# A change to a kernel

A Trainium2 kernel in raw Bass for eight cores. Each change is traced through the code before it is run; then its result is given, and at the end why.

## The inputs

From the reference program:

~~~python
D_MODEL = 2048
BATCH = 32
SEQ = 256
DEPTH = 2
DEC_BATCH = 2
DEC_SEQ = 1024
GRID_W = 64
D_MIX = D_MODEL
D_A = D_MIX // 2
D_B = D_MIX // 4
D_C = D_MIX - D_A - D_B
LRU_BLOCKS = 8
LRU_BW = D_A // LRU_BLOCKS
LRU_C = 8.0
CONV_A_W = 4
FNET_GROUPS = 4
FNET_GW = D_B // FNET_GROUPS
CONV_C_W = 31
D_IN = 2 * D_A + D_B + 2 * D_C
D_FF = ((8 * D_MODEL + 3 * 256 - 1) // (3 * 256)) * 256
N_MOD = 6
EPS = 1e-6
def setup_inputs(seed: int = 0) -> dict:
    key = jax.random.key(seed)
    ks = jax.random.split(key, 32)
    f32 = jnp.float32
    def nrm(k, shape, scale):
        return jax.random.normal(k, shape, f32) * scale
    a0 = jax.random.uniform(ks[12], (DEPTH, 2, D_A), f32, minval=0.9, maxval=0.999)
    return {
        "x_prompt": nrm(ks[0], (BATCH, SEQ, D_MODEL), 1.0),
        "x_sample": nrm(ks[1], (DEC_BATCH, DEC_SEQ, D_MODEL), 1.0),
        "c": nrm(ks[2], (DEC_BATCH, D_MODEL), 1.0),
        "state_lru": nrm(ks[3], (DEC_BATCH, DEPTH, 2, D_A), 1.0),
        "c_ctx": nrm(ks[4], (D_MODEL,), 1.0),
        "w_mod": nrm(ks[5], (DEPTH, D_MODEL, N_MOD * D_MODEL), 0.5 * D_MODEL ** -0.5),
        "b_mod": nrm(ks[6], (DEPTH, N_MOD * D_MODEL), 0.02),
        "norm_mix": 1.0 + nrm(ks[7], (DEPTH, D_MODEL), 0.02),
        "norm_ffn": 1.0 + nrm(ks[8], (DEPTH, D_MODEL), 0.02),
        "w_in": nrm(ks[9], (DEPTH, D_MODEL, D_IN), D_MODEL ** -0.5),
        "conv_a_w": nrm(ks[10], (DEPTH, CONV_A_W, D_A), CONV_A_W ** -0.5),
        "conv_a_b": nrm(ks[11], (DEPTH, D_A), 0.02),
        "lru_wa": nrm(ks[13], (DEPTH, 2, LRU_BLOCKS, LRU_BW, LRU_BW), LRU_BW ** -0.5),
        "lru_ba": nrm(ks[14], (DEPTH, 2, D_A), 0.02),
        "lru_wx": nrm(ks[15], (DEPTH, 2, LRU_BLOCKS, LRU_BW, LRU_BW), LRU_BW ** -0.5),
        "lru_bx": nrm(ks[16], (DEPTH, 2, D_A), 0.02),
        "lru_lam": jnp.log(a0) - jnp.log1p(-a0),
        "conv_c_w": nrm(ks[17], (DEPTH, CONV_C_W, D_C), CONV_C_W ** -0.5),
        "conv_c_b": nrm(ks[18], (DEPTH, D_C), 0.02),
        "ln_c_g": 1.0 + nrm(ks[19], (DEPTH, D_C), 0.02),
        "ln_c_b": nrm(ks[20], (DEPTH, D_C), 0.02),
        "out_norm": 1.0 + nrm(ks[21], (DEPTH, D_MIX), 0.02),
        "w_out": nrm(ks[22], (DEPTH, D_MIX, D_MODEL), D_MIX ** -0.5),
        "w_gu": nrm(ks[23], (DEPTH, D_MODEL, 2 * D_FF), D_MODEL ** -0.5),
        "w_down": nrm(ks[24], (DEPTH, D_FF, D_MODEL), D_FF ** -0.5),
        "final_norm": 1.0 + nrm(ks[25], (D_MODEL,), 0.02),
    }
~~~

## The kernel

This version passes the check below. Parts that the changes do not touch are left out, as marked.

~~~python
import math
from contextlib import ExitStack
import numpy as np
import concourse.bass as bass
import concourse.mybir as mybir
from concourse.bass_utils import run_bass_kernel_spmd
F32 = mybir.dt.float32
BF16 = mybir.dt.bfloat16
AF = mybir.ActivationFunctionType
ALU = mybir.AluOpType
D = 2048
NT = 1280
SEG = 256
NSEG = 5
L = 2
D_A, D_B, D_C = 1024, 512, 512
D_IN = 3584
D_FF = 5632
NHT = D_FF // 128
EPS = 1e-6
CH = [(0, 512), (512, 512), (1024, 256)]
CHSEG = [(0, 2), (2, 2), (4, 1)]
CJ = [0, 0, 1]
BLK = 4096
XW, MW = 21790, 10240
FTO = [0, 1, 2, 3, 4, 5, 6, 7, 8, 9, 13, 14, 15, 10, 11, 12]
PV_LAYER = [("nm", 16), ("nf", 16), ("caw", 32), ("cab", 8), ("ba", 16), ("bx", 16), ("lam", 16),
            ("ccb", 4), ("lng", 4), ("lnb", 4), ("on", 16), ("bmod", 96)]
PV_OFF = {}
# ... lines 30 to 36 left out
NPV = _o
HEAD = 3
COLS = {"out1": 3072, "inB": 2048, "dgC": 31 * 128}
# ... lines 40 to 57 left out
def ffn_nk(q):
    return 8 if q < 5 else 4
def ffn_order(q):
    ts = [q * 8 + tl for tl in range(ffn_nk(q))]
    if q == 0:
        return [(t, c) for c in range(3) for t in ts[:HEAD]] + [(t, c) for t in ts[HEAD:] for c in range(3)]
    return [(t, c) for t in ts for c in range(3)]
FFN_ALL = [tc for q in range(6) for tc in ffn_order(q)]
def plan():
    ev = []
    def use(b, few):
        ev.append((b, True, few))
        ev.append((b, False, few))
# ... lines 71 to 112 left out
def slots(ev):
    ends = {b: i for i, (b, begins, few) in enumerate(ev) if not begins}
    free = [-1] * 5
    out = {}
    for i, (b, begins, few) in enumerate(ev):
        if begins:
            s = min(range(3 if few else 5), key=lambda j: (free[j], j))
            assert free[s] < i
            free[s] = ends[b]
            out[b] = s
    return out
def ffn_of(b):
    if b[0] == "mod":
        return 0 if b[1] or b[2] >= 40 else None
    return b[1] if b[0] in ("gu", "down", "down5") else None
class Sig:
    def __init__(self, sem, counts):
        self.sem, self.counts, self.n, self.known = sem, counts, 0, bool(counts)
    def inc(self, *key, by=1):
        self.n += by
        self.counts[key] = self.n
        return self.sem, by
    def at(self, *key):
        return self.sem, self.counts[key] if self.known else self.counts.get(key, 1)
SIGNALS = [
    "pv", "cv", "h0", "mk", "dsm", "id", "post", *("xin%d" % i for i in range(16)), *("w%d" % i for i in range(5)),
    "lw0", "lw1", "yout", "xst",
    "init", "scv", "mod", "modv", "amod", "lrup", "lrupd", "scth", "xpos",
    "sq", "cs", "rsq", "rec", "dgr", "bc", "rst", "nmt", "hb", "hbv",
    "xa", "xpad", "ph", "conv", "xcb", "gate", "th", "ex", "as2", "sqr", "ya", "gel", "u", "fix", "scan", "st",
    "hsum", "mA",
    "inb", "xbt", "y", "ycp", "p1", "mB",
    "incv", "tg", "glu", "vph", "cc", "vc", "vcb", "vs", "lnm", "lnq", "lnv", "ln", "mC",
    "msc", "op", "tp", "xup",
    "gu", "sil", "actb", "dn", "fin",
]
class Signals:
    def __init__(self, nc, es, counts):
        self.of = {n: Sig(es.enter_context(nc.semaphore("s_" + n)), counts.setdefault(n, {})) for n in SIGNALS}
    def __getitem__(self, n):
        return self.of[n]
def build_once(counts):
    nc = bass.Bass("TRN2", target_bir_lowering=False)
    events = plan()
    blocks = [b for b, begins, _ in events if begins]
    slot_of = slots(events)
    main = {b: i for i, b in enumerate(b for b in blocks if b[0] != "P")}
    nmain = len(main)
    dr = {}
    dr["xT"] = nc.dram_tensor("xT", [128, 16, NT], F32, kind="ExternalInput").ap()
    dr["post"] = nc.dram_tensor("post", [128, 640], F32, kind="ExternalInput").ap()
    dr["cv"] = nc.dram_tensor("cv", [128, 32], F32, kind="ExternalInput").ap()
    dr["h0"] = nc.dram_tensor("h0", [128, L * 2 * 8 * NSEG], F32, kind="ExternalInput").ap()
    dr["mask"] = nc.dram_tensor("mask", [128, 4], F32, kind="ExternalInput").ap()
    dr["pv"] = nc.dram_tensor("pv", [128, NPV], F32, kind="ExternalInput").ap()
    dr["ws"] = nc.dram_tensor("ws", [nmain, 128, BLK], F32, kind="ExternalInput").ap()
    dr["pstr"] = nc.dram_tensor("pstr", [4, 128, BLK], F32, kind="ExternalInput").ap()
    dr["id"] = nc.dram_tensor("id", [128, 128], F32, kind="ExternalInput").ap()
    dr["dsm"] = nc.dram_tensor("dsm", [128, 1280], F32, kind="ExternalInput").ap()
    dr["lruw"] = nc.dram_tensor("lruw", [L * 8, 128, 512], F32, kind="ExternalInput").ap()
    dr["yT"] = nc.dram_tensor("yT", [128, 16, NT], F32, kind="ExternalOutput").ap()
    dr["st"] = nc.dram_tensor("st", [128, L * 2 * 8 * NSEG], F32, kind="ExternalOutput").ap()
    dr["xs"] = nc.dram_tensor("xs", [128, 16, NT], F32).ap()
    with ExitStack() as es:
        def sb(name, shape, dt):
            return es.enter_context(nc.sbuf_tensor("sb_" + name, shape, dt))
# ... lines 179 to 192 left out
        cst = sb("cst", [128, 4], F32)
# ... lines 194 to 197 left out
        rstd = sb("rstd", [128, NT], F32)
# ... lines 199 to 201 left out
        ps = es.enter_context(nc.psum_tensor("ps", [128, 8, 512], F32))
        S = Signals(nc, es, counts)
        block = es.enter_context(nc.Block())
        def f32(reg, off, *shape):
            ap = reg[:, off:off + int(np.prod(shape))]
            return ap.rearrange("p (a b) -> p a b", a=shape[0], b=shape[1]) if len(shape) == 2 else ap
        def b16(reg, off, *shape):
            n = int(np.prod(shape))
            ap = reg[:, off:off + n // 2].bitcast(BF16)[:, 0:n]
            if len(shape) == 2:
                ap = ap.rearrange("p (a b) -> p a b", a=shape[0], b=shape[1])
            if len(shape) == 3:
                ap = ap.rearrange("p (a b c) -> p a b c", a=shape[0], b=shape[1], c=shape[2])
            return ap
# ... lines 216 to 236 left out
        MG = {"A": mA, "B": mB, "C": mC}
        GROUPS = {"A": (8, 0), "B": (4, 8), "C": (4, 12)}
        actb = b16(mr, 0, 8, NT)
        th = f32(mr, 5120, 2, 512)
        tmps = [f32(mr, 5120, 512), f32(mr, 5632, 512), rstd[:, 0:512], rstd[:, 512:1024]]
        dg = f32(xr, 20480, 512)
        def pvc(name, l, col):
            return pv[:, PV_OFF[(name, l)] + col:PV_OFF[(name, l)] + col + 1]
        def pvs(name, l, n):
            return pv[:, PV_OFF[(name, l)]:PV_OFF[(name, l)] + n]
        def modc(l, i, kt, j):
            return modv[:, l, i * 16 + kt, j:j + 1]
        def wblk(b, k):
            s, n = slot_of[b], COLS.get(b[0], BLK)
            ap = wr[:, s, 0:n] if s < 3 else b16(mr, 6144 + 2048 * (s - 3), BLK)[:, 0:n]
            return ap.rearrange("p (k n) -> p k n", k=k, n=n // k)
        def landed(b):
            return S["w%d" % slot_of[b]].at(*b)
# ... lines 255 to 277 left out
        bank_of = {}
        @block.sync
        def _(sp):
            sp.dma_start(out=cvt[:], in_=dr["cv"]).then_inc(*S["cv"].inc(by=16))
            sp.dma_start(out=pv[:], in_=dr["pv"]).then_inc(*S["pv"].inc(by=16))
            sp.dma_start(out=post, in_=dr["post"]).then_inc(*S["post"].inc(by=16))
            for kt in range(16):
                sp.dma_start(out=x[:, kt, :], in_=dr["xT"][:, kt, :]).then_inc(*S["xin%d" % kt].inc(0, by=16))
            sp.dma_start(out=h0t[:], in_=dr["h0"]).then_inc(*S["h0"].inc(by=16))
            sp.dma_start(out=maskt[:], in_=dr["mask"]).then_inc(*S["mk"].inc(by=16))
            for l in range(L):
                src = dr["xT"] if l == 0 else dr["xs"]
                sp.wait_ge(*S["mA"].at(l, 7))
                if l:
                    sp.wait_ge(*S["xst"].at(15, 2))
                for kt in (0, 1, 2, 3, 5, 6, 7, 8, 9):
                    sp.dma_start(out=x[:, kt, :], in_=src[:, kt, :]).then_inc(*S["xin%d" % kt].inc(1 + l, by=16))
                sp.wait_ge(*S["cs"].at(("A", l), 7))
                sp.dma_start(out=x[:, 4, :], in_=src[:, 4, :]).then_inc(*S["xin4"].inc(1 + l, by=16))
                sp.wait_ge(*S["glu"].at(l, 3, 2))
                for kt in (13, 14, 15):
                    sp.dma_start(out=x[:, kt, :], in_=src[:, kt, :]).then_inc(*S["xin%d" % kt].inc(1 + l, by=16))
                sp.wait_ge(*S["mC"].at(l, 1))
                for kt in (10, 11, 12):
                    sp.dma_start(out=x[:, kt, :], in_=src[:, kt, :]).then_inc(*S["xin%d" % kt].inc(1 + l, by=16))
                for c, (t0, W) in enumerate(CH):
                    for kt in range(16):
                        if l == 0:
                            sp.wait_ge(*S["xup"].at(0, "down5", c, kt))
                            sp.dma_start(out=dr["xs"][:, kt, t0:t0 + W],
                                         in_=x[:, kt, t0:t0 + W]).then_inc(*S["xst"].inc(kt, c, by=16))
                        else:
                            sp.wait_ge(*S["fin"].at(kt, c))
                            sp.dma_start(out=dr["yT"][:, kt, t0:t0 + W],
                                         in_=x[:, kt, t0:t0 + W]).then_inc(*S["yout"].inc(kt, c, by=16))
            sp.wait_ge(*S["st"].at(L - 1, 7, 1))
            sp.dma_start(out=dr["st"], in_=stout[:]).then_inc(*S["yout"].inc("st", by=16))
            sp.wait_ge(*S["yout"].at("st"))
        @block.gpsimd
        def _(pool):
            held, inm = {}, set()
            pool.dma_start(out=ident[:], in_=dr["id"]).then_inc(*S["id"].inc(by=16))
            pool.dma_start(out=dsm[:], in_=dr["dsm"]).then_inc(*S["dsm"].inc(by=16))
            for b in blocks:
                if b[0] == "inA":
                    l, n = b[1], b[2]
                    if l or n >= 2:
                        pn = 8 * l + n - 2
                        pool.wait_ge(*S["gate"].at(pn // 8, pn % 8, 5, 1))
                    pool.dma_start(out=lruwb[:, n % 2, :],
                                   in_=dr["lruw"][l * 8 + n]).then_inc(*S["lw%d" % (n % 2)].inc(l, n, by=16))
                s, n = slot_of[b], COLS.get(b[0], BLK)
                if s in held:
                    pool.wait_ge(*consumed(held[s]))
                if s >= 3 and ffn_of(b) is not None and (s, ffn_of(b)) not in inm:
                    inm.add((s, ffn_of(b)))
                    pool.wait_ge(*S["tp"].at(ffn_of(b), "outC", 2, 15))
                held[s] = b
                src = dr["pstr"][b[2]] if b[0] == "P" else dr["ws"][main[b]]
                pool.dma_start(out=wblk(b, n // 128 if n % 512 else 8),
                               in_=src[:, 0:n].rearrange("p (a b) -> p a b", a=n // 128 if n % 512 else 8,
                                                         b=128 if n % 512 else n // 8)).then_inc(*S["w%d" % s].inc(*b, by=16))
        @block.tensor
        def _(pe):
            RINGS = {"main": [0, 1, 2], "gate": [3, 4, 5, 6], "four": [0, 1, 2, 3], "b4": [4], "b5": [5], "b6": [6],
                     "seven": [0, 1, 2, 3, 4, 5, 6]}
            def take(ring, key, release):
                i = ring_at.get(ring, 0)
                ring_at[ring] = i + 1
                bk = RINGS[ring][i % len(RINGS[ring])]
                if owner[bk] is not None:
                    pe.wait_ge(*owner[bk])
                owner[bk] = release
                bank_of[key] = bk
                return bk
            def group(bank, W, pairs, col=0):
                out = ps[:, bank, col:col + W]
                for i, (lt, rh) in enumerate(pairs):
                    ins = pe.matmul(out, lt, rh, start=(i == 0), stop=(i == len(pairs) - 1))
                return ins
            def dense(bank, W, t0, bv, col, rhs, nk):
                return group(bank, W, [(bv[:, kt, col:col + 128], rhs[:, kt, t0:t0 + W]) for kt in range(nk)])
            def mods(l, *at):
                for ml, b in mods_after(l, at):
                    bv = wblk(("mod", ml, b), 16)
                    pe.wait_ge(*landed(("mod", ml, b)))
                    if (ml, b) == (0, 16):
# ... lines 365 to 375 left out
            def tok_sums(bk, col, src, first, last):
                nb = src.shape[1] // 128
                for i in range(nb):
                    ins = pe.matmul(ps[:, bk, col + 2 * i:col + 2 * i + 2], src[:, i * 128:(i + 1) * 128], ones[:, 0:2],
                                    start=first and i == 0, stop=last and i == nb - 1)
                return ins
            def norm_sums(tag, c, i):
                W = CH[c][1]
                if i == 0:
                    last = ("nm", "nf").index(tag[0]) if tag[0] != "fn" else None
                    take(("b4", "b5", "b6")[c], (tag, c),
                         S["fin"].at(15, c) if last is None else S["nmt"].at(tag[1], last, c, 15))
                pe.wait_ge(*S["sq"].at(tag, i, c))
                tok_sums(bank_of[(tag, c)], 0, sqb[:, (3 * i + c if tag == ("nm", 0) else i) % 2, 0:W], i == 0, i == 15).then_inc(*S["cs"].inc(tag, i, c))
            def spread(tag, c, bk):
                W = CH[c][1]
                pe.wait_ge(*S["dgr"].at(tag, c))
                pe.matmul(ps[:, bk, 0:W], onesf[:], dg[:, 0:W], start=True, stop=True).then_inc(*S["bc"].inc(tag, c))
            def norm_spread(tag, c):
                spread(tag, c, bank_of[(tag, c)])
            def group_spread(tag, c):
                spread(tag, c, take("b6", ("bc", tag, c), S["rst"].at(tag, c)))
            def group_sums(l, g, i):
                tag, nt = (g, l), GROUPS[g][0]
                if i == 0:
                    take("b4" if g == "B" else "b5", tag, S["rsq"].at(tag))
                pe.wait_ge(*S["sq"].at(tag, i))
                tok_sums(bank_of[tag], 0, sq2[:, i % 2, :], i == 0, i == nt - 1).then_inc(*S["cs"].inc(tag, i))
            def ln_sums(l, j, c):
                t0, W = CH[c]
                if j == 0 and c == 0:
                    take("b4", ("ln", l), S["lnv"].at(l))
                bk = bank_of[("ln", l)]
                pe.wait_ge(*S["vcb"].at(l, j, c))
                tok_sums(bk, t0 // 64, sqb[:, 0, 0:W], j == 0 and c == 0, False)
                pe.wait_ge(*S["sq"].at(("L", l), j, c))
                tok_sums(bk, 20 + t0 // 64, sqb[:, 1, 0:W], False, j == 3 and c == 2).then_inc(*S["vs"].inc(l, j, c))
            def c_sums(l, j, c):
                t0, W = CH[c]
                tag = ("C", l)
                if j == 0 and c == 0:
                    take("b5", tag, S["rsq"].at(tag))
                pe.wait_ge(*S["sq"].at(tag, j, c))
                tok_sums(bank_of[tag], t0 // 64, sqb[:, (3 * j + c) % 2, 0:W], j == 0 and c == 0,
                         j == 3 and c == 2).then_inc(*S["cs"].inc(tag, j, c))
            def xa(l, n, c):
                b = ("inA", l, n)
                t0, W = CH[c]
                if c == 0:
                    pe.wait_ge(*landed(b))
                if n == 0:
                    pe.wait_ge(*S["hb"].at(l, 0, c, 15))
                    if l == 0:
                        pe.wait_ge(*S["hbv"].at(c, 9))
                bk = take("main", ("xa", l, n, c), S["xpad"].at(l, n, c))
                dense(bk, W, t0, wblk(b, 16), 0, hb, 16).then_inc(*S["xa"].inc(l, n, c))
            def gates(l, n, p):
                lw = lruwb[:, n % 2, :].rearrange("p (g j) -> p g j", g=4, j=128)
                d, c = p // 3, p % 3
                t0, W = CH[c]
                if p == 0:
                    pe.wait_ge(*S["lw%d" % (n % 2)].at(l, n))
                    pe.wait_ge(*S["xcb"].at(l, n))
                for g in range(2):
                    bk = take("gate", ("gate", l, n, p, g), S["th"].at(l, n, p, g))
                    group(bk, W, [(lw[:, 2 * g + d, :], xcb[:, t0:t0 + W])]).then_inc(*S["gate"].inc(l, n, p, g))
            def ya(l, n, c):
                t0, W = CH[c]
                bk = take("main" if n else "gate", ("ya", l, n, c), S["gel"].at(l, n, c))
                dense(bk, W, t0, wblk(("inA", l, n), 16), 128, hb, 16).then_inc(*S["ya"].inc(l, n, c))
            def y_dft(l, tile, parts):
                for s in parts:
                    for st in (2 * s, 2 * s + 1):
                        if st in (0, 4, 8):
                            pe.wait_ge(*S["xbt"].at(l, tile, st // 4))
                        if st % 2 == 0:
                            bk = take("gate", ("y", l, tile, s), S["ycp"].at(l, tile, s))
                        ins = group(bk, 256, [(xbT[:, tile % 2, st * 128:(st + 1) * 128], ccsc)], col=256 * (st % 2))
                    ins.then_inc(*S["y"].inc(l, tile, s))
            def in_b(l, tile, c):
                t0, W = CH[c]
                b = ("inB", l, tile)
                if c == 0:
                    pe.wait_ge(*landed(b))
                bk = take("main", ("inb", l, tile, c), S["xbt"].at(l, tile, c))
                dense(bk, W, t0, wblk(b, 16), 0, hb, 16).then_inc(*S["inb"].inc(l, tile, c))
            def p_dft(l, h, tile):
                Y = Ys[tile]
# ... lines 464 to 598 left out
            def ffn(l):
                for q in range(6):
                    nk = ffn_nk(q)
                    for t, c in ffn_order(q):
                        t0, W = CH[c]
                        b = ("gu", l, t)
                        bv = wblk(b, 16)
                        if c == 0:
                            pe.wait_ge(*landed(b))
                        if t == 0:
                            pe.wait_ge(*S["hb"].at(l, 1, c, 15))
                        for h in range(2):
                            release = S["actb"].at(l, t, c) if h else S["sil"].at(l, t, c)
                            bk = take("seven", ("gu", l, t, c, h), release)
                            dense(bk, W, t0, bv, 128 * h, hb, 16).then_inc(*S["gu"].inc(l, t, c, h))
                        if c == 2:
                            mods(l, "F", t)
                    if q == 5:
                        return
                    for i in range(48):
                        r, fl, c = i // 12, i // 3 % 4, i % 3
                        t0, W = CH[c]
                        b = ("down", l, q, r)
                        if i % 12 == 0:
                            pe.wait_ge(*landed(b))
                        if i < 3:
                            pe.wait_ge(*S["actb"].at(l, q * 8 + nk - 1, c))
                        bk = take("seven", ("dn", l, q, i), S["xup"].at(l, ("F", q), i))
                        dense(bk, W, t0, wblk(b, 8), 128 * fl, actb, nk).then_inc(*S["dn"].inc(l, q, i))
            pe.wait_ge(*S["init"].at())
            pe.wait_ge(*S["scv"].at(2))
# ... lines 630 to 646 left out
        def _(act):
            def square(tag, i, c, k, src):
                W = CH[c][1]
                act.activation(out=sqb[:, k % 2, 0:W], in_=src, func=AF.Square, scale=1.0).then_inc(*S["sq"].inc(tag, i, c))
            def norm_square(tag, c, i):
                t0, W = CH[c]
                if c or i >= 2:
                    pk = 16 * c + i - 2
                    act.wait_ge(*S["cs"].at(tag, pk % 16, pk // 16))
                square(tag, i, c, i, x[:, i, t0:t0 + W])
            def root(tag, c, n):
                if c is None:
                    nb, key = 10, tag
                    act.wait_ge(*(S["cs"].at(tag, n - 1, 2) if tag[0] == "C" else S["cs"].at(tag, n - 1)))
                else:
                    nb, key = CH[c][1] // 128, (tag, c)
                    act.wait_ge(*S["cs"].at(tag, n - 1, c))
                act.activation(out=rt[:, c or 0, 0:nb], in_=ps[:, bank_of[key], 0:2 * nb:2], func=AF.Sqrt,
                               scale=1.0 / (n * 128),
                               bias=cst[:, 0:1]).then_inc(*(S["rsq"].inc(tag) if c is None else S["rsq"].inc(tag, c)))
            def spread_out(tag, c, to):
                t0, W = CH[c]
                act.wait_ge(*S["bc"].at(tag, c))
                act.activation(out=to[:, t0:t0 + W], in_=ps[:, bank_of[("bc", tag, c)], 0:W], func=AF.Copy,
                               scale=1.0).then_inc(*S["rst"].inc(tag, c))
            def shift(l, which, c):
                si = 0 if which == 0 else 3
                t0, W = CH[c]
                act.wait_ge(*S["modv"].at(l, which, 1))
                for kt in range(16):
                    act.wait_ge(*S["nmt"].at(l, which, c, kt))
                    act.activation(out=hb[:, kt, t0:t0 + W], in_=tmps[kt % 4][:, 0:W], func=AF.Identity, scale=1.0,
                                   bias=modc(l, si, kt, CJ[c])).then_inc(*S["hb"].inc(l, which, c, kt))
            def lru_params(l):
                act.activation(out=lrup[:, l, 2, :], in_=pvs("lam", l, 16), func=AF.Exp,
                               scale=-1.0).then_inc(*S["lrup"].inc(l, 0))
                act.wait_ge(*S["lrup"].at(l, 0))
                act.activation(out=lrup[:, l, 2, :], in_=lrup[:, l, 2, :], func=AF.Ln, scale=1.0,
                               bias=cst[:, 1:2]).then_inc(*S["lrup"].inc(l, 1))
            def xpad_in(l, n, c):
                t0, W = CH[c]
                g0, ng = CHSEG[c]
                act.wait_ge(*S["xa"].at(l, n, c))
                act.activation(out=xpads[n % 2][:, g0:g0 + ng, 2:258],
                               in_=ps[:, bank_of[("xa", l, n, c)], 0:W].rearrange("p (a b) -> p a b", a=ng, b=SEG),
                               func=AF.Copy, scale=1.0).then_inc(*S["xpad"].inc(l, n, c))
            def xcb_in(l, n):
                act.wait_ge(*S["conv"].at(l, n, 3))
                act.activation(out=xcb, in_=xcs[n % 2], func=AF.Copy, scale=1.0).then_inc(*S["xcb"].inc(l, n))
            def tanhs(l, n, p):
                d, c = p // 3, p % 3
                t0, W = CH[c]
                for g, to in enumerate((aset[n % 2][d], uset[n % 2][d])):
                    act.wait_ge(*S["gate"].at(l, n, p, g))
                    act.activation(out=to[:, t0:t0 + W], in_=ps[:, bank_of[("gate", l, n, p, g)], 0:W], func=AF.Tanh,
                                   scale=0.5, bias=lrup[:, l, g, d * 8 + n:d * 8 + n + 1]).then_inc(
                                       *S["th"].inc(l, n, p, g))
            def gelu(l, n, c):
                t0, W = CH[c]
                act.wait_ge(*S["ya"].at(l, n, c))
                act.activation(out=Gs[n % 2][:, t0:t0 + W], in_=ps[:, bank_of[("ya", l, n, c)], 0:W],
                               func=AF.Gelu_apprx_tanh, scale=1.0).then_inc(*S["gel"].inc(l, n, c))
            def exp_a(l, n, d):
                a = aset[n % 2][d]
                act.wait_ge(*S["th"].at(l, n, 3 * d + 2, 1))
                act.activation(out=a, in_=a, func=AF.Exp, scale=lrup[:, l, 2, d * 8 + n:d * 8 + n + 1],
                               bias=lrup[:, l, 2, d * 8 + n:d * 8 + n + 1]).then_inc(*S["ex"].inc(l, n, d))
            def square_a(l, n, d):
                act.wait_ge(*S["ex"].at(l, n, d))
                if l or n:
                    pn = 8 * l + n - 1
                    act.wait_ge(*S["u"].at(pn // 8, pn % 8, d, 0))
                act.activation(out=sr[d], in_=aset[n % 2][d], func=AF.Square, scale=1.0).then_inc(*S["as2"].inc(l, n, d))
            def root_a(l, n, d):
                act.wait_ge(*S["as2"].at(l, n, d))
                act.activation(out=sr[d], in_=sr[d], func=AF.Sqrt, scale=-1.0,
                               bias=cst[:, 1:2]).then_inc(*S["sqr"].inc(l, n, d))
            def stage_ab(l):
                act.wait_ge(*S["lrupd"].at(l, 4))
# ... lines 726 to 733 left out
                for n in range(8):
# ... lines 735 to 754 left out
                    if 1 <= n <= 4:
                        for s in range(5):
                            act.wait_ge(*S["y"].at(l, n - 1, s))
                            act.activation(out=Ys[n - 1][:, 2 * s:2 * s + 2, :],
                                           in_=ps[:, bank_of[("y", l, n - 1, s)], 0:512].rearrange(
                                               "p (a b) -> p a b", a=2, b=256),
                                           func=AF.Copy, scale=1.0).then_inc(*S["ycp"].inc(l, n - 1, s))
                    if n < 7:
                        xcb_in(l, n + 1)
            def glu_gate(l, j, c):
                t0, W = CH[c]
                act.wait_ge(*S["incv"].at(l, j, c, 1))
                if j:
                    act.wait_ge(*S["glu"].at(l, j - 1, c))
                act.activation(out=T1[:, t0:t0 + W], in_=ps[:, bank_of[("incv", l, j, c, 1)], 0:W], func=AF.Tanh,
                               scale=0.5).then_inc(*S["tg"].inc(l, j, c))
            def conv_out(l, j, c):
                t0, W = CH[c]
                act.wait_ge(*S["cc"].at(l, j, c))
                act.activation(out=vcs[j][:, t0:t0 + W], in_=ps[:, bank_of[("cc", l, j, c)], 0:W], func=AF.Identity,
                               scale=0.5, bias=pvc("ccb", l, j)).then_inc(*S["vc"].inc(l, j, c))
            def group_square(l, g, i):
                tag = (g, l)
                if i >= 2:
                    act.wait_ge(*S["cs"].at(tag, i - 2))
                elif g == "A":
                    act.wait_ge(*S["cs"].at(("B", l), i + 2))
                if g == "A":
                    act.wait_ge(*S["mA"].at(l, i))
                act.activation(out=sq2[:, i % 2, :], in_=MG[g][:, i, :], func=AF.Square,
                               scale=1.0).then_inc(*S["sq"].inc(tag, i))
            def stage_c(l):
                for c in range(3):
# ... lines 788 to 828 left out
            def ln_parts(l, j, c):
                t0, W = CH[c]
                act.wait_ge(*S["vc"].at(l, j, c))
                if j or c:
                    act.wait_ge(*S["vs"].at(l, (3 * j + c - 1) // 3, (3 * j + c - 1) % 3))
                act.activation(out=sqb[:, 0, 0:W], in_=vcs[j][:, t0:t0 + W], func=AF.Copy,
                               scale=1.0).then_inc(*S["vcb"].inc(l, j, c))
                square(("L", l), j, c, 1, vcs[j][:, t0:t0 + W])
            def stage_out(l):
# ... lines 838 to 841 left out
                act.activation(out=rt[:, 3, :], in_=rt[:, 3, :], func=AF.Sqrt, scale=1.0,
                               bias=cst[:, 0:1]).then_inc(*S["rsq"].inc(("lrs", l)))
                act.wait_ge(*S["msc"].at(l, "A", 7))
                for c in range(3):
                    spread_out(("mean", l), c, mean)
                for c in range(3):
                    spread_out(("lrs", l), c, rstd)
                for j in range(4):
                    act.wait_ge(*S["ln"].at(l, j, 1))
                    act.activation(out=mC[:, j, :], in_=vcs[j], func=AF.Silu, scale=pvc("lng", l, j),
                                   bias=pvc("lnb", l, j)).then_inc(*S["mC"].inc(l, j))
                    act.wait_ge(*S["mC"].at(l, j))
                    for c, (t0, W) in enumerate(CH):
                        k = 3 * j + c
                        if k >= 2:
                            act.wait_ge(*S["cs"].at(("C", l), (k - 2) // 3, (k - 2) % 3))
                        square(("C", l), j, c, k, mC[:, j, t0:t0 + W])
                root(("C", l), None, 4)
                for c in range(3):
                    spread_out(("C", l), c, rstd)
            def tail_pass(l, kind, tag, to):
                for c in range(3):
                    for i in range(16):
                        act.wait_ge(*S["xup"].at(l, kind, c, i))
                        norm_square(tag, c, i)
                    root(tag, c, 16)
                for c in range(3):
                    if to is not None:
                        shift(*to, c)
            def ffn(l):
                act.wait_ge(*S["hb"].at(l, 1, 2, 15))
                for k, (t, c) in enumerate(FFN_ALL):
                    t0, W = CH[c]
                    act.wait_ge(*S["gu"].at(l, t, c, 0))
                    if k >= 2:
                        act.wait_ge(*S["actb"].at(l, *FFN_ALL[k - 2]))
                    act.activation(out=th[:, k % 2, 0:W], in_=ps[:, bank_of[("gu", l, t, c, 0)], 0:W],
                                   func=AF.Silu, scale=1.0).then_inc(*S["sil"].inc(l, t, c))
            act.wait_ge(*S["cv"].at())
            act.activation(out=cvth[:], in_=cvt[:], func=AF.Tanh, scale=0.5).then_inc(*S["scth"].inc())
            act.wait_ge(*S["init"].at())
            act.wait_ge(*S["pv"].at())
            for l in range(L):
                lru_params(l)
            for k in range(48):
                i, c = k // 3, k % 3
                t0, W = CH[c]
                if c == 0:
                    act.wait_ge(*S["xpos"].at(0, i))
                if k >= 2:
                    act.wait_ge(*S["cs"].at(("nm", 0), (k - 2) // 3, (k - 2) % 3))
                square(("nm", 0), i, c, k, x[:, i, t0:t0 + W])
            for c in range(3):
                root(("nm", 0), c, 16)
            act.wait_ge(*S["modv"].at(0, 0, 1))
            act.wait_ge(*S["amod"].at(0, 0, 1))
            for c, (t0, W) in enumerate(CH):
                for kt in range(10, 16):
                    act.wait_ge(*S["nmt"].at(0, 0, c, kt))
                    act.activation(out=hb[:, kt, t0:t0 + W], in_=x[:, kt, t0:t0 + W], func=AF.Identity,
                                   scale=Amod[:, 0, 0, kt, CJ[c]:CJ[c] + 1],
                                   bias=modc(0, 0, kt, CJ[c])).then_inc(*S["hb"].inc(0, 0, c, kt))
            for l in range(L):
                stage_ab(l)
# ... lines 906 to 911 left out
        def _(dve):
            spreads = None
            def recip(tag, c):
                nb = 10 if c is None else CH[c][1] // 128
                r = rt[:, 3 if tag[0] == "lrs" else (c or 0), 0:nb]
                key = (tag,) if c is None else (tag, c)
                dve.wait_ge(*S["rsq"].at(*key))
                dve.reciprocal(out=r, in_=r).then_inc(*S["rec"].inc(*key))
                dve.wait_ge(*S["rec"].at(*key))
            def diagonal(tag, c, r):
                nonlocal spreads
                nb = CH[c][1] // 128
                if spreads is not None:
                    dve.wait_ge(*spreads)
                spreads = S["bc"].at(tag, c)
                dve.tensor_tensor(out=dg[:, 0:128 * nb].rearrange("p (a b) -> p a b", a=nb, b=128),
                                  in0=ident[:].unsqueeze(1).to_broadcast([128, nb, 128]),
                                  in1=r.unsqueeze(2).to_broadcast([128, nb, 128]),
                                  op=ALU.mult).then_inc(*S["dgr"].inc(tag, c))
            def norm_prep(tag, c):
                recip(tag, c)
                diagonal(tag, c, rt[:, c, 0:CH[c][1] // 128])
            def group_prep(tag, c, row=0):
                diagonal(tag, c, rt[:, row, CH[c][0] // 128:(CH[c][0] + CH[c][1]) // 128])
# ... lines 936 to 951 left out
            def lru_params(l):
                dve.tensor_scalar(out=lrup[:, l, 0, :], in0=pvs("ba", l, 16), scalar1=0.5, scalar2=None,
                                  op0=ALU.mult).then_inc(*S["lrupd"].inc(l, 2))
                dve.tensor_scalar(out=lrup[:, l, 1, :], in0=pvs("bx", l, 16), scalar1=0.5, scalar2=None,
                                  op0=ALU.mult).then_inc(*S["lrupd"].inc(l, 3))
                dve.wait_ge(*S["lrup"].at(l, 1))
                dve.tensor_scalar(out=lrup[:, l, 2, :], in0=lrup[:, l, 2, :], scalar1=-4.0, scalar2=None,
                                  op0=ALU.mult).then_inc(*S["lrupd"].inc(l, 4))
            def add_pos(kt, at):
                xv = x[:, kt, 0:1024].rearrange("p (a b) -> p a b", a=16, b=64)
                if kt < 8:
                    tb = post[:, kt * 16:kt * 16 + 16].unsqueeze(2).to_broadcast([128, 16, 64])
                else:
                    tb = post[:, 128 + (kt - 8) * 64:192 + (kt - 8) * 64].unsqueeze(1).to_broadcast([128, 16, 64])
                dve.wait_ge(*S["xin%d" % kt].at(at))
                dve.tensor_tensor(out=xv, in0=xv, in1=tb, op=ALU.add).then_inc(*S["xpos"].inc(at, kt))
            def norm(l, which, c):
                tag = (("nm", "nf")[which], l)
                t0, W = CH[c]
                dve.wait_ge(*S["amod"].at(l, which, 1))
                dve.wait_ge(*S["bc"].at(tag, c))
                for kt in range(16):
                    k = 16 * c + kt
                    if k >= 4:
                        dve.wait_ge(*S["hb"].at(l, which, (k - 4) // 16, (k - 4) % 16))
                    dve.scalar_tensor_tensor(out=tmps[kt % 4][:, 0:W], in0=x[:, kt, t0:t0 + W],
                                             scalar=Amod[:, l, which, kt, CJ[c]:CJ[c] + 1],
                                             in1=ps[:, bank_of[(tag, c)], 0:W],
                                             op0=ALU.mult, op1=ALU.mult).then_inc(*S["nmt"].inc(l, which, c, kt))
                    if c == 0 and kt == 3:
                        norm_prep(tag, 2)
            def scale_group(l, g, i):
                nt, g0 = GROUPS[g]
                dve.wait_ge(*S["rst"].at((g, l), 2))
                dve.scalar_tensor_tensor(out=MG[g][:, i, :], in0=MG[g][:, i, :], scalar=pvc("on", l, g0 + i),
                                         in1=rstd[:, :], op0=ALU.mult, op1=ALU.mult).then_inc(*S["msc"].inc(l, g, i))
            def update(bank, gate, l, ft, c, key):
                t0, W = CH[c]
                dve.scalar_tensor_tensor(out=x[:, ft, t0:t0 + W], in0=ps[:, bank, 0:W], scalar=modc(l, gate, ft, CJ[c]),
                                         in1=x[:, ft, t0:t0 + W], op0=ALU.mult, op1=ALU.add).then_inc(*S["xup"].inc(l, *key))
# ... lines 992 to 1038 left out
            def out_a(l, n):
                u, v = uset[n % 2]
                dve.wait_ge(*S["st"].at(l, n, 1))
                dve.tensor_tensor(out=u, in0=u, in1=v, op=ALU.add).then_inc(*S["hsum"].inc(l, n))
                dve.wait_ge(*S["hsum"].at(l, n))
                dve.wait_ge(*S["gel"].at(l, n, 2))
                dve.tensor_tensor(out=mA[:, n, :], in0=u, in1=Gs[n % 2], op=ALU.mult).then_inc(*S["mA"].inc(l, n))
            def fill(l, n):
                if n < 4:
                    for c, (t0, W) in enumerate(CH):
                        dve.wait_ge(*S["inb"].at(l, n, c))
                        dve.tensor_copy(out=xbT[:, n % 2, t0:t0 + W],
                                        in_=ps[:, bank_of[("inb", l, n, c)], 0:W]).then_inc(*S["xbt"].inc(l, n, c))
                for h in ([n - 4] if n >= 4 else []) + ([4] if n == 7 else []):
                    for tile in range(4):
                        dve.wait_ge(*S["p1"].at(l, h, tile))
                        dve.tensor_copy(out=mB[:, tile, 256 * h:256 * (h + 1)],
                                        in_=ps[:, bank_of[("p1", l, h, tile)], 0:256]).then_inc(*S["mB"].inc(l, h, tile))
            def stage_ab(l):
                conv(l, 0)
                for n in range(8):
                    if n < 7:
                        conv(l, n + 1)
                    fill(l, n)
                    lru(l, n, 0)
                    lru(l, n, 1)
                    out_a(l, n)
# ... lines 1066 to 1106 left out
            def ln_stats(l):
                bk = bank_of[("ln", l)]
                dve.wait_ge(*S["vs"].at(l, 3, 2))
                dve.tensor_scalar(out=rt[:, 1, :], in0=ps[:, bk, 0:20:2], scalar1=1.0 / D_C, scalar2=None,
                                  op0=ALU.mult).then_inc(*S["lnm"].inc(l))
                dve.wait_ge(*S["lnm"].at(l))
                dve.tensor_tensor(out=rt[:, 2, :], in0=rt[:, 1, :], in1=rt[:, 1, :],
                                  op=ALU.mult).then_inc(*S["lnq"].inc(l))
                dve.wait_ge(*S["lnq"].at(l))
                dve.scalar_tensor_tensor(out=rt[:, 3, :], in0=ps[:, bk, 20:40:2], scalar=1.0 / D_C, in1=rt[:, 2, :],
                                         op0=ALU.mult, op1=ALU.subtract).then_inc(*S["lnv"].inc(l))
            def ln_apply(l, j, h):
                if h == 0:
                    dve.wait_ge(*S["rst"].at(("mean", l), 2))
                    dve.tensor_tensor(out=vcs[j], in0=vcs[j], in1=mean, op=ALU.subtract).then_inc(*S["ln"].inc(l, j, 0))
                else:
                    dve.wait_ge(*S["ln"].at(l, j, 0))
                    dve.wait_ge(*S["rst"].at(("lrs", l), 2))
                    dve.tensor_tensor(out=vcs[j], in0=vcs[j], in1=rstd[:, :], op=ALU.mult).then_inc(*S["ln"].inc(l, j, 1))
            def stage_out(l):
                dve.wait_ge(*S["modv"].at(l, 2, 1))
                for i in range(48):
# ... lines 1129 to 1143 left out
                    if 9 <= i <= 14:
                        group_prep((("mean", "lrs")[(i - 9) // 3], l), (i - 9) % 3, (1, 3)[(i - 9) // 3])
                    if 17 <= i <= 24:
                        ln_apply(l, (i - 17) // 2, (i - 17) % 2)
                    if i == 35:
                        recip(("C", l), None)
                    if 36 <= i <= 38:
                        group_prep(("C", l), i - 36)
                    if 42 <= i <= 45:
                        scale_group(l, "C", i - 42)
            def tail_pass(l, kind, gate, tag, to):
                for c in range(3):
                    for ft in range(16):
                        dve.wait_ge(*S["tp"].at(l, kind, c, ft))
                        update(bank_of[("tp", l, kind, c, ft)], gate, l, ft, c, (kind, c, ft))
                        if c and ft == 5:
                            norm_prep(tag, c - 1)
                for c in range(3):
                    after(c, to)
            def after(c, to):
                if to is not None:
                    norm(*to, c)
                    return
                t0, W = CH[c]
                dve.wait_ge(*S["bc"].at(("fn", 0), c))
                for kt in range(16):
                    dve.scalar_tensor_tensor(out=x[:, kt, t0:t0 + W], in0=x[:, kt, t0:t0 + W], scalar=pvc("fn", 0, kt),
                                             in1=ps[:, bank_of[(("fn", 0), c)], 0:W], op0=ALU.mult,
                                             op1=ALU.mult).then_inc(*S["fin"].inc(kt, c))
                    if c == 0 and kt == 3:
                        norm_prep(("fn", 0), 2)
            def ffn(l):
                for q in range(6):
                    for t, c in ffn_order(q):
                        t0, W = CH[c]
                        if l == 0 and t == 4 and c == 0:
                            mod_final(0, 3)
                        dve.wait_ge(*S["sil"].at(l, t, c))
                        dve.wait_ge(*S["gu"].at(l, t, c, 1))
                        if q and t % 8 == 0 and c == 0:
                            dve.wait_ge(*S["dn"].at(l, q - 1, 47))
                        dve.tensor_tensor(out=actb[:, t % 8, t0:t0 + W], in0=th[:, FFN_ALL.index((t, c)) % 2, 0:W],
                                          in1=ps[:, bank_of[("gu", l, t, c, 1)], 0:W],
                                          op=ALU.mult).then_inc(*S["actb"].inc(l, t, c))
                    if q == 5:
                        if l == 0:
                            for part in range(4):
                                mod_final(1, part)
                        return
                    if q == 0:
                        dve.wait_ge(*S["modv"].at(l, 3, 1))
                    for i in range(48):
                        ft, c = i // 3, i % 3
                        dve.wait_ge(*S["dn"].at(l, q, i))
                        update(bank_of[("dn", l, q, i)], 5, l, ft, c, (("F", q), i))
            dve.memset(cst[:, 0:1], EPS)
# ... lines 1200 to 1222 left out
            for c, (t0, W) in enumerate(CH):
                dve.wait_ge(*S["bc"].at(("nm", 0), c))
                for kt in range(16):
                    dve.tensor_tensor(out=x[:, kt, t0:t0 + W], in0=x[:, kt, t0:t0 + W],
# ... lines 1227 to 1246 left out
def build_program():
    counts = {}
    build_once(counts)
    return build_once(counts)
def _fm(v, ntile):
    return np.ascontiguousarray(np.asarray(v, np.float32).reshape(ntile, 128).T)
def _pos_embed():
    t = np.arange(1024)
    r = (t // 64).astype(np.float32)
    col = (t % 64).astype(np.float32)
    nf = D // 4
    omega = (1.0 / (np.float32(10000.0) ** (np.arange(nf, dtype=np.float32) / np.float32(nf)))).astype(np.float32)
    def enc(p):
        ang = (p[:, None] * omega[None, :]).astype(np.float32)
        return np.concatenate([np.sin(ang), np.cos(ang)], axis=-1)
    return np.concatenate([enc(r), enc(col)], axis=-1).astype(np.float32)
def _pos_table():
    pe = _pos_embed().reshape(16, 64, 16, 128)
    by_row = pe[:, 0, 0:8, :].transpose(2, 1, 0).reshape(128, 128)
    by_col = pe[0, :, 8:16, :].transpose(2, 1, 0).reshape(128, 512)
    return np.ascontiguousarray(np.concatenate([by_row, by_col], axis=1))
def _kblock(w, kt):
    ncols = w.shape[1]
    return w.reshape(kt, 128, ncols).transpose(1, 0, 2).reshape(128, kt * ncols)
def _dft_mats():
    def cs(n):
        k = np.arange(n, dtype=np.float64)
        ang = 2.0 * np.pi * np.outer(k, k) / n
        return np.cos(ang), np.sin(ang)
# ... lines 1276 to 1287 left out
    def pblocks(pc, pns):
        out = np.zeros((4, 128, BLK), np.float32)
        for q in range(4):
            out[q, :, 0:2048] = _kblock(pc[:, q * 256:(q + 1) * 256], 8)
            out[q, :, 2048:4096] = _kblock(pns[:, q * 256:(q + 1) * 256], 8)
        return out
# ... lines 1294 to 1299 left out
_CACHE = {}
def prepare_inputs(x_prompt, x_sample, c, state_lru, c_ctx, w_mod, b_mod, norm_mix, norm_ffn, w_in,
# ... lines 1302 to 1314 left out
    def put(name, l, arr):
        o = PV_OFF[(name, l)]
        pv[:, o:o + arr.shape[1]] = arr
# ... lines 1318 to 1385 left out
    for core in range(8):
        if core < 2:
            X = np.concatenate([x_sample[core], x_prompt[core]], axis=0)
            cv0 = c[core]
        else:
            X = np.concatenate([x_prompt[2 + 5 * (core - 2) + i] for i in range(5)], axis=0)
# ... lines 1392 to 1407 left out
def kernel(**inputs):
    f32 = np.float32
    in_maps = prepare_inputs(**inputs)
    if "nc" not in _CACHE:
        _CACHE["nc"] = build_program()
    nc = _CACHE["nc"]
    res = run_bass_kernel_spmd(nc, in_maps, core_ids=list(range(8)))
    return assemble(res.results)
def assemble(results):
# ... lines 1417 to 1420 left out
    for core in range(8):
        r = results[core]
        Y = np.asarray(r["yT"], f32).transpose(2, 1, 0).reshape(NT, D)
# ... lines 1424 to 1436 left out
~~~

## The check

Each version is built for the chip and then run in the instruction-level simulator with its race detector on. The run must end, and the outputs must be finite and agree with the reference within bounds. A version can fail by a data race, a semaphore race, a deadlock, NaN or inf, wrong values, a read of memory that it has not written, or a refusal by the build. The simulator fills memory that was never written with NaN and refuses most reads of bytes that still belong to an earlier tile.

## Change 1, to the kernel above

~~~diff
--- before.py
+++ after.py
@@ -144,7 +144,7 @@
     "inb", "xbt", "y", "ycp", "p1", "mB",
     "incv", "tg", "glu", "vph", "cc", "vc", "vcb", "vs", "lnm", "lnq", "lnv", "ln", "mC",
     "msc", "op", "tp", "xup",
-    "gu", "sil", "actb", "dn", "fin",
+    "gu", "sil", "actb", "dn", "fin", "finp", "fcp", "fgx",
 ]
 class Signals:
     def __init__(self, nc, es, counts):
@@ -307,7 +307,7 @@
                             sp.dma_start(out=dr["xs"][:, kt, t0:t0 + W],
                                          in_=x[:, kt, t0:t0 + W]).then_inc(*S["xst"].inc(kt, c, by=16))
                         else:
-                            sp.wait_ge(*S["fin"].at(kt, c))
+                            sp.wait_ge(*S["finp" if kt % 3 == 2 else "fin"].at(kt, c))
                             sp.dma_start(out=dr["yT"][:, kt, t0:t0 + W],
                                          in_=x[:, kt, t0:t0 + W]).then_inc(*S["yout"].inc(kt, c, by=16))
             sp.wait_ge(*S["st"].at(L - 1, 7, 1))
@@ -337,6 +337,12 @@
                 pool.dma_start(out=wblk(b, n // 128 if n % 512 else 8),
                                in_=src[:, 0:n].rearrange("p (a b) -> p a b", a=n // 128 if n % 512 else 8,
                                                          b=128 if n % 512 else n // 8)).then_inc(*S["w%d" % s].inc(*b, by=16))
+            for c, (t0, W) in enumerate(CH):
+                pool.wait_ge(*S["fcp"].at(c))
+                for kt in range(2, 16, 3):
+                    pool.wait_ge(*S["fgx"].at(kt, c))
+                    pool.tensor_tensor(out=x[:, kt, t0:t0 + W], in0=x[:, kt, t0:t0 + W], in1=rstd[:, t0:t0 + W],
+                                       op=ALU.mult).then_inc(*S["finp"].inc(kt, c))
         @block.tensor
         def _(pe):
             RINGS = {"main": [0, 1, 2], "gate": [3, 4, 5, 6], "four": [0, 1, 2, 3], "b4": [4], "b5": [5], "b6": [6],
@@ -865,9 +871,20 @@
                         act.wait_ge(*S["xup"].at(l, kind, c, i))
                         norm_square(tag, c, i)
                     root(tag, c, 16)
+                    if to is None:
+                        t0, W = CH[c]
+                        for kt in range(2, 16, 3):
+                            act.wait_ge(*S["sq"].at(tag, kt, c))
+                            act.activation(out=x[:, kt, t0:t0 + W], in_=x[:, kt, t0:t0 + W], func=AF.Identity,
+                                           scale=pvc("fn", 0, kt), bias=cst[:, 2:3]).then_inc(*S["fgx"].inc(kt, c))
                 for c in range(3):
                     if to is not None:
                         shift(*to, c)
+                    else:
+                        t0, W = CH[c]
+                        act.wait_ge(*S["bc"].at(tag, c))
+                        act.activation(out=rstd[:, t0:t0 + W], in_=ps[:, bank_of[(tag, c)], 0:W], func=AF.Copy,
+                                       scale=1.0).then_inc(*S["fcp"].inc(c))
             def ffn(l):
                 act.wait_ge(*S["hb"].at(l, 1, 2, 15))
                 for k, (t, c) in enumerate(FFN_ALL):
@@ -1166,7 +1183,7 @@
                     return
                 t0, W = CH[c]
                 dve.wait_ge(*S["bc"].at(("fn", 0), c))
-                for kt in range(16):
+                for kt in [k for k in range(16) if k % 3 != 2]:
                     dve.scalar_tensor_tensor(out=x[:, kt, t0:t0 + W], in0=x[:, kt, t0:t0 + W], scalar=pvc("fn", 0, kt),
                                              in1=ps[:, bank_of[(("fn", 0), c)], 0:W], op0=ALU.mult,
                                              op1=ALU.mult).then_inc(*S["fin"].inc(kt, c))
~~~

### Trace

1. The diff, hunk by hunk.
 - `SIGNALS` gains `finp`, `fcp`, `fgx`.
 - SP's last-layer store waits on `finp` for kt in {2, 5, 8, 11, 14}, otherwise on `fin`.
 - Pool, after its weight loop, multiplies those five tiles of `x` by `rstd` for each chunk and increments `finp`.
 - ACT's `tail_pass`, for `to is None`, scales those tiles in place with `pvc("fn", 0, kt)` and bias `cst[:, 2:3]` (`fgx`), then copies the bank of `(tag, c)` to `rstd` (`fcp`).
 - DVE's final pass drops the five tiles.

2. Semaphore number. The old list has 7 + 16 + 5 + 4 names in its first two lines and 65 after them, 97 in all; three more make 100. The Trainium skill's overview page gives the 256 on the core, of which some are reserved; there is room for these.

3. Counts. Does a skipped `fin` key break a wait? DVE increments (0,0), (1,0), (3,0), (4,0), (6,0) and so on, 11 per chunk, 33 in total. `S["fin"].at(kt, c)` on SP is asked only for kt % 3 != 2, all keys that exist. The release `S["fin"].at(15, c)` in `norm_sums` also exists, since 15 % 3 = 0. `finp` and `fgx` run c-major over 2, 5, 8, 11, 14, reaching 5, 10, 15. `fcp` reaches 1, 2, 3. Each has one incrementing engine and is consumed in the same order.

4. The hook `if c == 0 and kt == 3: norm_prep(("fn", 0), 2)`. Is kt = 3 still visited? The list is 0, 1, 3, 4, 6, 7, 9, 10, 12, 13, 15, so it is, and chunk 2's diagonal is still produced.

5. Deadlock. ACT finishes `root(tag, 2, 16)`, then five Identities, then waits `bc(tag, 0)`. The chunk 2 copy waits `bc(tag, 2)`, which needs `dgr` from DVE's hook, which needs `rsq(("fn",0),2)`, already issued ahead of it by ACT. DVE's final pass waits for nothing new. Pool waits `fcp` and `fgx`, both from ACT, after its last weight load. No circle appears. The PE part of the tail is left out, but its waits are not altered.

6. In-place Identity on `x`. First trip kt = 2, c = 0: `act.wait_ge(*S["xup"].at(l, kind, c, i))` already ordered DVE's update before the square, and `S["sq"].at(tag, 2, 0)` orders the square's read before the overwrite. Middle trip kt = 8, c = 1 and last trip kt = 14, c = 2 read the same way. DVE no longer touches these five tiles in the final pass, so it neither reads nor writes them against ACT. The sum of squares reads `sqb`, not the scaled tile, so the statistic is of the unscaled `x`.

7. Pool's in-place multiply. `fgx` at (kt, c) covers ACT's write of `x`; `fcp` at c covers ACT's write of `rstd[:, t0:t0 + W]`. SP's store then waits `finp` at (kt, c). All operands are SBUF, fp32 and `[128, W]`, so Pool stays off PSUM. The product x · fn · r equals the old expression apart from rounding.

8. `rstd` as destination. `tmps[2]` and `tmps[3]` alias `rstd[:, 0:1024]`. Could an old reader or writer remain? DVE's last writes there are layer 1's `nf` norm; ACT waited `nmt` for each and read them itself in `shift`, and its `ffn(l)` begins with `act.wait_ge(*S["hb"].at(l, 1, 2, 15))`. Those accesses are complete long before the tail. Columns 1024 to 1279 were last read by the scaling of group C, whose results feed the earlier out-projection.

9. `bias=cst[:, 2:3]`. The buffer is `[128, 4]`; the printed uses are columns 0 (`EPS`) and 1. Who writes column 2? The memsets after `dve.memset(cst[:, 0:1], EPS)` fall in lines 1200 to 1222, which are left out. If it holds zero, the formula is right. This cannot be settled from the printed lines, and no verdict is placed on it.

10. The bank of `(tag, c)`. Before the change, after `spread` wrote it, DVE alone read it. Now ACT reads it too: `act.wait_ge(*S["bc"].at(tag, c))`, then `in_=ps[:, bank_of[(tag, c)], 0:W]`. DVE waits `S["bc"].at(("fn", 0), c)`, then reads `ps[:, bank_of[(("fn", 0), c)], 0:W]`. Both follow the same PE increment. Does anything order the two readers? ACT does not wait `fin`; DVE does not wait `fcp`. Nothing in the printed lines does.

11. Do they meet in time? Take c = 0, bank 4. DVE runs kt 0, 1, 3, then the hook, whose `recip` waits `rsq` of chunk 2. That increment comes from ACT's last `root`. DVE then does a reciprocal and a diagonal and resumes kt = 4, 6, 7, 9, 10, 12, 13, 15: eight reads of 512 columns from bank 4. By the Vector page's 1 element per cycle for fp32 PSUM, each takes more than 530 ns, so over 4 µs together.
 ACT after the same `root` issues five Identities of W = 256. By the ScalarE page's rates, each is about 0.2 µs of elements plus a few tenths of fixed cost, so about 2 to 3 µs in all. It then reads bank 4. That read falls inside DVE's run of eight. For chunk 1 the ACT copy of bank 5 may come before DVE reaches it, but again only by timing.

12. Is read against read harmless? The Trainium skill's PSUM page says two engines on one bank × quadrant at once raise `PSUM_COLLISION`, with ScalarE-read against VectorE-read expressly included, and that colliding reads mostly return wrong data. Both operands span all 128 partitions, so every quadrant is shared. The printed passing code keeps such pairs apart: in the FFN, ACT reads the h = 0 bank and DVE the h = 1 bank; `spread_out` gives its bank to ACT alone. This pair is an unordered bank conflict.

13. Weighing. Counts, deadlock, in-place order and the reuse of `rstd` all close. Column 2 of `cst` rests on unseen lines. The fault that follows from printed lines is the simultaneous ACT and DVE read of banks 4 to 6 in the final norm, likely already on bank 4. The remaining doubt is whether the detector counts two reads as a conflict; the chip does. The forecast is a failure by PSUM bank conflict.

Verdict before the run: it fails with a data race (chance of passing: 42 in 100).

### Result

The version failed with a data race.

~~~text
PsumBankConflict: PSUM bank conflict (core 0): Activation READ(ps) and the earlier DVE READ(ps) both use PSUM bank 4, partitions 0-31, and nothing orders them: the earlier instruction is DVE instruction #1895 and engine Activation is only synchronized with DVE instructions through #1892.
Prior Instruction I-33665 : DVE TensorScalarPtr out=[dt.float32@sb_x_set+3840:[[21790, 128], [1, 512]]] in=[dt.float32@sb_x_set+3840:[[21790, 128], [1, 512]], dt.float32@sb_pv_set+491:[[504, 128], [1, 1]], dt.float32@ps_set+2048:[[4096, 128], [1, 512]]] op0=AluOpType.mult reverse0=False op1=AluOpType.mult reverse1=False apply_transpose=False is_tensor_scalar_addr=False is_scalar_tensor_tensor=True is_tensor_tensor_scan=False negate_second_output=False  update:S[s_fin]++1
Current Instruction I-29657 : ACT Activation out=[dt.float32@sb_rstd_set:[[1280, 128], [1, 512]]] in=[dt.float32@ps_set+2048:[[4096, 128], [1, 512]], 0, 1, 0] func=ActivationFunctionType.Copy  update:S[s_fcp]++1
~~~

## Trying a fix

Step 10 found it. `sb_x_set+3840` is kt = 3, c = 0 in DVE #1895; ACT's `s_fcp` copy reads the same bank 4, synchronized only through #1892. DVE must wait `fcp` at c before its reads, which keeps Pool's early start, unlike ACT waiting `fin`.

~~~diff
--- before.py
+++ after.py
@@ -1184,4 +1184,5 @@
                 t0, W = CH[c]
                 dve.wait_ge(*S["bc"].at(("fn", 0), c))
+                dve.wait_ge(*S["fcp"].at(c))
                 for kt in [k for k in range(16) if k % 3 != 2]:
                     dve.scalar_tensor_tensor(out=x[:, kt, t0:t0 + W], in0=x[:, kt, t0:t0 + W], scalar=pvc("fn", 0, kt),
~~~

Each ACT copy now precedes all DVE reads of its bank, on banks 4, 5 and 6. The copies of chunks 0 and 1 need diagonals made in DVE's update pass; chunk 2's needs the hook at c = 0, kt = 3, ahead of the wait for `fcp` at 2. So no circle shows. `fcp` has one incrementing engine. The hidden PE order and column 2 of `cst`, likely zero, remain the risks. Chance of passing: 88 in 100.

The patched version passed the check.

The pass confirms that one wait closes the conflict and adds no deadlock. The patch cures it: DVE's reads follow ACT's copy, though DVE's `bc` wait becomes redundant. "DVE must wait `fcp`" is too strong; ACT waiting `fin` would order them too. Given up is DVE's start on chunk 0 beside ACT's chunk 2 root and Identities. The "likely zero" for `cst` guessed at left-out lines. The patched version was not run on a chip.

## Why change 1 failed

The rule comes from the message and the Trainium skill's PSUM page: two engines must not access one PSUM bank and quadrant unordered, reads against reads included.

Before the change, in the final norm, ACT read this bank only in `root`, before the spread, and afterwards DVE alone read it. A chip would be harmed if the reads overlap, by an error and, mostly, wrong data. This kernel on a chip: not run.

The trace in hindsight. Step 10 decided it, by finding two readers behind one `bc` increment; step 12 supplied the read-against-read rule. Step 11's claim that the ACT copy "falls inside DVE's run of eight" was a timing estimate which the message does not confirm: the named DVE read comes before the hook, and the check rests on missing order, not overlap.

Step 13's doubt whether two reads count is settled: they do. Step 9 rested on left-out lines; the patched version still uses `cst[:, 2:3]` and passes, so column 2 is written and its value is acceptable. The pass also agrees with steps 3 to 8, including the `rstd` reuse and the absence of deadlock.

To carry over. When a change makes a second engine read or write a PSUM bank and quadrant that another engine already uses, check that waits, direct or through other engines, order the two accesses; a shared wait on the producer does not order two readers.
